# A change to a kernel

A Trainium2 kernel in raw Bass. Each change is traced through the code before it is run; then its result is given, and at the end why.

## The inputs

From the reference program:

~~~python
D_MODEL = 1024
BATCH = 1
SEQ = 128
DEPTH = 2
DEC_BATCH = 1
DEC_SEQ = 128
PAST_LEN = 128
GRID_W = 64
EPS = 1e-6
MIN_GATE = 1e-30
ROPE_BASE = 10000.0
Q_BLOCK = 128
H_DA = 8
DA_QK = 32
DA_V = 64
H_RET = 4
RET_DK = 64
RET_DV = 64
RET_CHUNK = 64
H_HG = 4
HG_DK = 64
HG_DV = 64
HG_CHUNK = 16
D_DA_QK = H_DA * 2 * DA_QK
D_DA_V = H_DA * DA_V
D_RET_QK = H_RET * RET_DK
D_RET_V = H_RET * RET_DV
D_HG_K = H_HG * HG_DK
D_HG_V = H_HG * HG_DV
IN_SPLITS = (D_DA_QK, D_DA_QK, D_DA_V,
             D_RET_QK, D_RET_QK, D_RET_V, D_RET_V,
             D_HG_K, D_HG_K, D_HG_K, D_HG_V, D_HG_V)
D_IN = 2 * D_DA_QK + D_DA_V + 2 * D_RET_QK + 2 * D_RET_V + 3 * D_HG_K + 2 * D_HG_V
D_MIX = D_DA_V + D_RET_V + D_HG_V
N_EXPERTS = 16
N_GROUPS = 4
EXPERTS_PER_GROUP = 4
TOP_K = 2
D_EXPERT = 512
MASKED_SCORE = -2.0
kernel_name = "hybrid_diffusion_prefix_step"
~~~

The reference program's inputs, by name, type and shape:

~~~text
x_prompt: float32 [1, 128, 1024]
x_sample: float32 [1, 128, 1024]
cache_k: float32 [1, 2, 128, 8, 2, 32]
cache_v: float32 [1, 2, 128, 8, 64]
state_ret: float32 [1, 2, 2, 4, 64, 64]
state_hgrn: float32 [1, 2, 2, 4, 64, 64]
c: float32 [1, 1024]
c_ctx: float32 [1024]
w_in: float32 [2, 1024, 3840]
w_out: float32 [2, 1024, 1024]
w_ada: float32 [2, 1024, 6144]
b_ada: float32 [2, 6144]
norm_mix: float32 [2, 1024]
norm_ffn: float32 [2, 1024]
da_qnorm: float32 [2, 32]
da_knorm: float32 [2, 32]
da_lambda: float32 [2, 4, 32]
da_subln: float32 [2, 64]
ret_decay: float32 [2, 2, 4]
ret_norm: float32 [2, 64]
hg_lb: float32 [2, 256]
hg_norm: float32 [2, 64]
w_router: float32 [1024, 16]
router_bias: float32 [16]
w_gate: float32 [2, 16, 1024, 512]
w_up: float32 [2, 16, 1024, 512]
w_down: float32 [2, 16, 512, 1024]
~~~

## The kernel

This version passes the check below. Parts that the changes do not touch are left out, as marked.

~~~python
import itertools
import math
from contextlib import ExitStack
import numpy as np
import concourse.bass as bass
from concourse import mybir
from concourse.alu_op_type import AluOpType as ALU
P = 128
D = 1024
KC = D // P
L = 2
NG = 2
# ... lines 13 to 15 left out
NE, DE = 16, 512
# ... lines 17 to 28 left out
KH = KC // 2
BLK = 512
# ... lines 31 to 39 left out
N_TOK = 2560
LN_LOW = 2.0 ** -60
GRID_W = 64
def host_constants():
# ... lines 44 to 59 left out
    rows = P // GRID_W
# ... lines 61 to 101 left out
class Counts:
# ... lines 103 to 105 left out
        self.last = None
# ... lines 107 to 115 left out
    def before(self, sem, l=None):
        return self.value(sem, f"L{self.l if l is None else l}", 0)
    def of(self, *label, l=None):
        return self.sem(self.find(label, l)[0])
    def at(self, *label, l=None):
        return self.value(*self.find(label, l))
    def makes(self, *label):
        self.last = (label[0], *self.led.made(label[0], label))
        return self.sem(label[0])
    def last_value(self):
        return self.value(*self.last)
    def claim(self, b):
        where, n = self.led.made(f"bank{b}_claim")
        t = self.led.totals
        for w in SECTIONS:
            t[(f"bank{b}_free", w)] = t.get((f"bank{b}_full", w), 0)
        return self.value(f"bank{b}_free", where, n - 1)
    def fills(self, b, *label):
        self.led.made(f"bank{b}_full", label)
        return self.sem(f"bank{b}_full")
    def freed(self, read, *label):
        sem, where, n = self.find(read)
        sem = sem.replace("_full", "_free")
        if label:
            self.led.found[((where, self.led.turn) if where[0] == "T" else where, *label)] = (sem, where, n)
        self.last = (sem, where, n)
        return self.sem(sem)
    def bank(self, *read):
        return int(self.find(read)[0][4])
# ... lines 145 to 150 left out
def build(nc, io, known, final=False):
# ... lines 152 to 158 left out
    with ExitStack() as ctx:
        sems = {}
        def S(name):
            if name not in sems:
                sems[name] = ctx.enter_context(nc.semaphore(name))
            return sems[name]
        def sb(name, *shape):
            return ctx.enter_context(nc.sbuf_tensor(name, [P, *shape], f32))
        ps = ctx.enter_context(nc.psum_tensor("ps", [P, 8, BLK], f32))
        ring = sb("ring", RING, KH, BLK)
        x = sb("x", NG, D)
        proj = sb("proj", NG, N_TOK)
        xs = sb("xs", NG, D)
        hnT = sb("hnT", KC, NG * P)
        modX, modG = sb("modX", BLK), sb("modG", BLK)
        modTs = sb("modT", L, 4, KC, NG)
        C = {}
# ... lines 176 to 199 left out
        wrt, rbias = C["wrt"].rearrange("p (k e) -> p k e", k=KC), C["rbias"]
# ... lines 201 to 207 left out
        stat = sb("stat", NG, 64)
        sq, t1, nsq = sb("sq", D), sb("t1", D), sb("nsq", BLK)
# ... lines 210 to 224 left out
        gt, seatno = sb("gt", NG, NE), sb("seatno", NG, NE)
# ... lines 226 to 231 left out
        rt = sb("rt", 14, NG, NE)
        pf = proj[:].rearrange("p g n -> p (g n)")
        ge, gs, act = (pf[:, i * BLK:(i + 1) * BLK] for i in range(3))
        actT = pf[:, 3 * BLK:4 * BLK].rearrange("p (k s) -> p k s", k=KE)
        xT = pf[:, 4 * BLK:6 * BLK].rearrange("p (k s) -> p k s", k=KC)
        ys = pf[:, 6 * BLK:8 * BLK].rearrange("p (h n) -> p h n", h=2)
        by_group = lambda a: a.rearrange("p (g s) -> p g s", g=NG)
        seat, seatG, picked_token, seatT1 = (by_group(pf[:, 4 * D + i * NG * P:4 * D + (i + 1) * NG * P]) for i in range(4))
        seatT = (by_group(part(modX, 0, NG * P)), seatT1, by_group(part(modX, NG * P, NG * P)))
        gathered_rows = (sq[:].rearrange("p (k q) -> p k q", k=KC), t1[:].rearrange("p (k q) -> p k q", k=KC))
# ... lines 242 to 247 stand in the diff
        zeros = zero[:].bitcast(mybir.dt.bfloat16)
        def flat_slot(s):
            if s < RING:
                return ring[:, s].rearrange("p k n -> p (k n)")
            return (eP[:, 1], wT[:].rearrange("p a n -> p (a n)"), home_qc[:], home_ra[:], home_kd[:])[s - RING]
        kept = {"e0": eP[:, 0], "e1": eP[:, 1], "wT": flat_slot(HOME["wT"]), "kc": home_kc[:], "es": home_es[:],
                "hn": hnT[:].rearrange("p k t -> p (k t)"), "xy": xy[:].rearrange("p a h t -> p (a h t)"), "fa": fa[:]}
        def by_k(s, n):
            return flat_slot(s)[:, 0:KH * n].rearrange("p (k n) -> p k n", n=n)
        def tok(g):
            return slice(g * P, (g + 1) * P)
# ... lines 259 to 272 left out
        w_ada = ap["w_ada"].rearrange("l (p k) (v n) -> p l k v n", k=KC, n=D)
# ... lines 274 to 285 left out
        def _(sp):
# ... lines 287 to 291 left out
            def load(dst_cols, src, s=None):
# ... lines 293 to 300 left out
                sp.dma_start(dst_cols(s), src).then_inc(S(f"slot{s}_loaded"), 16)
# ... lines 302 to 372 left out
        def _(pe):
# ... lines 374 to 376 left out
            def mm(*a, **k):
                ins = nc.tensor.matmul(*a, **k)
                return ins
            def pay(ins):
                if owed:
                    s = owed.pop(0)
                    ins.then_inc(S(f"{s}_spent" if s in KEPT else f"slot{s}_used"), 1)
                return ins
# ... lines 385 to 390 left out
            def sweep(out, lhs, rhs, n, free_group=False):
                for k in range(n):
                    last = mm(out, lhs(k), rhs(k), start=(k == 0), stop=(k == n - 1), skip_group_check=free_group)
                    if k < n - 1:
                        pay(last)
                return last
            def step_pattern(i, d):
                return C["tri"][:, (2 * i + d) * P:(2 * i + d + 1) * P]
            def bank_of_transposes(label, sources, b=None):
                if b is None:
                    b = (0, 3)[n_tr[0] % 2]
                    n_tr[0] += 1
                pe.wait_ge(S(f"bank{b}_free"), c.claim(b))
                for i, src in enumerate(sources):
                    last = nc.tensor.transpose(ps[:, b, i * P:(i + 1) * P], src, C["ident"][:])
                    if i < len(sources) - 1:
                        pay(last)
                last.then_inc(c.fills(b, *label), 1)
            def transposed(stage, rows, g, banks=(None, None)):
                pe.wait_ge(c.of(rows, g), c.at(rows, g))
# ... lines 411 to 413 left out
            def stream_zeros(b, n):
                for _ in range(n):
                    mm(ps[:, b, :], zeros[:, 0:P], zeros[:, 0:BLK], start=True, stop=True, skip_group_check=True)
            def claim_for_norm():
                b = (0, 3)[n_tr[0] % 2]
                n_tr[0] += 1
                pe.wait_ge(S(f"bank{b}_free"), c.claim(b))
                return b
            def normalized_group(stage, factors, g, ahead=None, first=None):
                xv = xs[:, g].rearrange("p (k q) -> p k q", k=KC)
                for h in range(2):
                    b = claim_for_norm() if h or first is None else first
                    if not h and ahead is not None:
                        ahead(b)
                    pe.wait_ge(c.of(factors, g, h), c.at(factors, g, h))
                    for k in range(KH):
                        last = nc.tensor.transpose(ps[:, b, k * P:(k + 1) * P], xv[:, KH * h + k, :], C["ident"][:])
                        if k < KH - 1:
                            pay(last)
                    last.then_inc(c.fills(b, stage + "T", g, h), 1)
            def copied_group(stage, g):
                for h in range(2):
                    pe.wait_ge(c.of(stage + "S", g, h), c.at(stage + "S", g, h))
# ... lines 437 to 440 left out
            def ada_step(l, what, k):
                b = 1
                if k == 0:
                    pe.wait_ge(S(f"bank{b}_free"), c.claim(b))
# ... lines 445 to 451 left out
                if k == KC - 1:
                    last.then_inc(c.fills(b, "ada", l, what), 1)
# ... lines 454 to 458 left out
            for l in range(L):
# ... lines 460 to 462 left out
                def modulation_by_feature(l, norm, b=0):
                    pe.wait_ge(c.of("modX", l, norm), c.at("modX", l, norm))
                    pe.wait_ge(S(f"bank{b}_free"), c.claim(b))
# ... lines 466 to 469 left out
                    last.then_inc(c.fills(b, "modT", l, norm), 1)
# ... lines 471 to 490 left out
                def next_bank():
                    b = next(turn_of_banks)
                    pe.wait_ge(S(f"bank{b}_free"), c.claim(b))
                    return b
                def by_head(name, p, ss):
# ... lines 496 to 504 left out
                    last.then_inc(c.fills(b, "projP", name, p), 1)
                    if p:
                        owed.extend(ss)
                def by_head_and_group(name, p, ss, b):
# ... lines 509 to 521 left out
                    last.then_inc(c.fills(b, "projP", name, p), 1)
                def queries_by_head_pair(ss):
# ... lines 524 to 529 left out
                    last.then_inc(c.fills(b, "projP", "q"), 1)
                    owed.extend(ss)
                def by_head_pair(a, hp, ss, b=None):
# ... lines 533 to 538 left out
                    if hp:
                        last.then_inc(c.fills(b, "projP", "r", a), 1)
# ... lines 541 to 543 left out
                def by_token(name, g, half, ss, b=None):
# ... lines 545 to 549 left out
                    if half:
                        last.then_inc(c.fills(b, "projP", name, g), 1)
# ... lines 552 to 554 left out
                def diagonal(g):
                    pe.wait_ge(c.of("hq"), c.at("hq"))
                    b = 4 + 2 * g
                    pe.wait_ge(S(f"bank{b}_free"), c.claim(b))
                    for h in range(HR):
                        last = mm(ps[:, b, h * P:(h + 1) * P], X[:, h, tok(g)], Y[:, h, tok(g)], start=True, stop=True)
                    last.then_inc(c.fills(b, "hD", g), 1)
                def level(g, lv):
                    b = 4 + 2 * g
                    for r in range(2):
                        pe.wait_ge(S(f"bank{b + r}_free"), c.claim(b + r))
                    pe.wait_ge(c.of("hX", g, lv), c.at("hX", g, lv))
                    pe.wait_ge(c.of("hY", g, lv), c.at("hY", g, lv))
                    for h in range(HR):
                        for r, (keys, queries) in enumerate(((X, Y), (Y, X))):
# ... lines 570 to 573 left out
                            if h == HR - 1:
                                last.then_inc(c.fills(b + r, "hS", g, lv, r), 1)
                            else:
                                pay(last)
                def hg_values(g):
# ... lines 579 to 588 left out
                    last.then_inc(c.fills(b, "ho", g), 1)
# ... lines 590 to 592 left out
                def end_state(i, name, vals):
                    b = 2
                    pe.wait_ge(S(f"bank{b}_free"), c.claim(b))
# ... lines 596 to 598 left out
                    last.then_inc(c.fills(b, name + "state"), 1)
# ... lines 600 to 603 left out
                def da_scores(g, p):
                    nk, nm = 1 + g, 4 // (1 + g)
                    for j in range(4):
                        pe.wait_ge(S(f"bank{4 + j}_free"), c.claim(4 + j))
# ... lines 608 to 611 left out
                    for mi in range(nm):
                        m = p * nm + mi
                        for j in range(4):
# ... lines 615 to 617 left out
                            if mi == nm - 1:
                                last.then_inc(c.fills(4 + j, "score", g, p, j), 1)
# ... lines 620 to 625 left out
                def da_values(g, p):
# ... lines 627 to 637 left out
                    last.then_inc(c.fills(b, "dao", g, p), 1)
                def ret_scores(g):
                    for hl in range(2):
                        pe.wait_ge(S(f"bank{4 + 2 * g + hl}_free"), c.claim(4 + 2 * g + hl))
                    pe.wait_ge(c.of("projS", "r", 0), c.at("projS", "r", 0))
                    pe.wait_ge(c.of("projS", "r", 1), c.at("projS", "r", 1))
                    for hp in range(2):
                        for hl in range(2):
                            q = slice(64 * hl, 64 * hl + 64)
                            last = mm(ps[:, 4 + 2 * g + hl, hp * P:(hp + 1) * P], rkT[q, hp, tok(g)], rqT[q, hp, tok(g)], start=True, stop=True)
                            if hp:
                                last.then_inc(c.fills(4 + 2 * g + hl, "rS", g, hl), 1)
                def ret_values(g):
# ... lines 651 to 661 left out
                    last.then_inc(c.fills(b, "ro", g), 1)
# ... lines 663 to 721 left out
                bank_of_transposes(("ctxkT", 1), [ctxk[:, m * P:(m + 1) * P] for m in range(4)], next(turn_of_banks))
# ... lines 723 to 738 left out
                da_values(1, 0)
                by_token("s", 0, 1, ss, b)
                modulation_by_feature(l, 1, next(turn_of_banks))
                da_weights(1, 1)
                bank_of_transposes(("rkd",), [rkT[:, hp, tok(0)] for hp in range(2)], next(turn_of_banks))
                b = by_token("s", 1, 0, ss)
                ret_values(0)
                by_token("s", 1, 1, ss, b)
                ada_behind("s")
# ... lines 748 to 759 stand in the diff
                out_slots = [[slot(), slot()]]
                copied_group("mix", 0)
                out_of(0, 0)
                out_of(1, 0)
                transposed("mix", "mixed", 1)
                end_state(0, "r", T_RV)
                out_slots.append([slot(), slot()])
                out_of(2, 0)
                out_of(3, 0)
                copied_group("mix", 1)
                out_of(0, 1)
                out_of(1, 1)
# ... lines 772 to 793 stand in the diff
                stream_zeros(2, 9 if l else 7)
                pe.wait_ge(c.of("picks", 0), c.at("picks", 0))
                picked = rt[:, 13]
                mm(ps[:, 2, 0:NG * NE], step_pattern(1, 1), picked.rearrange("p g e -> p (g e)"), start=True, stop=False, skip_group_check=True)
                mm(ps[:, 2, NE:2 * NE], C["ones"][:], picked[:, 0], start=False, stop=True, skip_group_check=True)
                for g in range(NG):
                    last = mm(ps[:, 2, 2 * NE:3 * NE], C["ones"][:], picked[:, g], start=(g == 0), stop=(g == 1), skip_group_check=True)
                last.then_inc(c.fills(2, "ahead"), 1)
                for g in range(NG):
                    for h in range(2):
                        pe.wait_ge(c.of("rowsS", g, h), c.at("rowsS", g, h))
                pe.wait_ge(S("bank0_free"), c.claim(0))
                stream_zeros(0, 5)
                mm(ps[:, 0, :], zeros[:, 0:P], zeros[:, 0:BLK], start=True, stop=True).then_inc(c.fills(0, "idle"), 1)
                mm(ps[:, 0, :], zeros[:, 0:P], zeros[:, 0:BLK], start=True, stop=True).then_inc(S("bank0_free"), 1)
                pe.wait_ge(S("rounds"), l + 2)
                c.cum[l + 1] = count_of_rounds(pe, l + 1)
                with pe.Fori(c.cum[l], c.cum[l + 1]) as r:
# ... lines 812 to 814 left out
                    def gather():
                        led.turn = 0
                        pe.wait_ge(c.of("seat", 0), c.at("seat", 0))
                        for half in range(2):
                            pe.wait_ge(S(f"bank{half}_free"), c.claim(half))
                            for k in range(KH):
                                for g in range(NG):
                                    last = mm(ps[:, half, k * P:(k + 1) * P], rows[:, g, KH * half + k, :], seat[:, g, :], start=(g == 0), stop=(g == 1))
                                    if not (k == KH - 1 and g):
                                        pay(last)
                            last.then_inc(c.fills(half, "xT", half), 1)
                    def scatter(t, h):
# ... lines 827 to 829 left out
                        for g in range(NG):
                            pay(mm(ps[:, 4 + 2 * g + h, :], seatT[t % 3][:, g, :], ys[:, h, :], start=False, stop=False, skip_group_check=True))
# ... lines 832 to 845 left out
                    for t in range(TURNS):
                        led.turn = t
                        for i in range(2):
                            pe.wait_ge(S(f"bank{2 + i}_free"), c.claim(2 + i))
# ... lines 850 to 865 left out
                            last.then_inc(c.fills(2 + i, "gu", i), 1)
# ... lines 867 to 877 left out
                        for h in range(2):
                            pe.wait_ge(S(f"bank{2 + h}_free"), c.claim(2 + h))
                        for half in range(2):
# ... lines 881 to 886 left out
                            for h in range(2):
# ... lines 888 to 895 left out
                                if half:
                                    last.then_inc(c.fills(2 + h, "yP", h), 1)
# ... lines 898 to 909 left out
                for b in range(4, 8):
                    pe.sem_inc(c.fills(b, "y", b - 4), 1)
            assert not owed
        @block.vector
        def _(dve):
            c = Counts(led, S)
            led.where = "start"
            tt, ts, stt = v.tensor_tensor, v.tensor_scalar, v.scalar_tensor_tensor
            step = ["dve_step"]
            def st(ins, *label):
                ins.then_inc(c.makes(*(label or (step[0],))), 1)
                dve.wait_ge(S(c.last[0]), c.last_value())
# ... lines 922 to 939 left out
            for l in range(L):
                c.l = l
                led.where = f"L{l}"
                modT = modTs[:, l]
                def normed(stage, g):
                    dve.wait_ge(c.of(stage + "r", g), c.at(stage + "r", g))
# ... lines 946 to 948 left out
                def modulation_by_feature(l, norm):
                    dve.wait_ge(c.of("modT", l, norm), c.at("modT", l, norm))
# ... lines 951 to 956 left out
                    ins.then_inc(c.freed(("modT", l, norm)), 1)
                    dve.wait_ge(S(c.last[0]), c.last_value())
# ... lines 959 to 962 left out
                def shifted(stage, a, halves):
                    dve.wait_ge(c.of("modS", l, a, l=l - (a == 0)), c.at("modS", l, a, l=l - (a == 0)))
                    for g, h in halves:
                        dve.wait_ge(c.of(stage + "T", g, h), c.at(stage + "T", g, h))
                        b = c.bank(stage + "T", g, h)
                        for k in range(4):
                            kc = 4 * h + k
                            ins = ts(hnT[:, kc, tok(g)], ps[:, b, k * P:(k + 1) * P], modT[:, 2 * a + 1, kc, one(g)], modT[:, 2 * a, kc, one(g)], ALU.mult, ALU.add)
                        ins.then_inc(c.freed((stage + "T", g, h), stage + "S", g, h), 1)
                        dve.wait_ge(S(c.last[0]), c.last_value())
                if l == 0:
                    for h in range(2):
                        dve.wait_ge(c.of("hn1T", 0, h), c.at("hn1T", 0, h))
                        b = c.bank("hn1T", 0, h)
                        v.tensor_copy(hnT[:, KH * h:KH * (h + 1), 0:P], ps[:, b].rearrange("p (k t) -> p k t", k=KH)).then_inc(c.freed(("hn1T", 0, h)), 1)
                        dve.wait_ge(S(c.last[0]), c.last_value())
# ... lines 979 to 1028 left out
                def gates(p):
# ... lines 1030 to 1032 left out
                    ts(E, ps[:, b], -80.0, None, ALU.max).then_inc(c.freed(("projP", "f", p), "zc", p), 1)
                    dve.wait_ge(S(c.last[0]), c.last_value())
# ... lines 1035 to 1046 left out
                def queries():
# ... lines 1048 to 1052 left out
                    for to, at in ((Y, 0), (X, 64)):
                        for hl in range(2):
                            q = slice(64 * hl, 64 * hl + 64)
                            ins = tt(to[at:at + 64].rearrange("p (hp hl) t -> p hl hp t", hl=2)[:, hl], dhd(ps[q, b]), dhd(E[q]), ALU.mult)
                            if to is X and hl:
                                ins.then_inc(c.freed(("projP", "q"), "hq"), 1)
                                dve.wait_ge(S(c.last[0]), c.last_value())
# ... lines 1060 to 1071 left out
                def evac_block(name, g=0):
                    dve.wait_ge(c.of("projP", name, g), c.at("projP", name, g))
                    b = c.bank("projP", name, g)
                    v.tensor_copy(proj[:, g, T_OF[name]:T_OF[name] + BLK], ps[:, b]).then_inc(c.freed(("projP", name, g), "projS", name, g), 1)
                    dve.wait_ge(S(c.last[0]), c.last_value())
                def weights(g, p):
                    s = eslot(g, p)
                    for i in range(2):
                        dve.wait_ge(c.of("wPT", g, p, i), c.at("wPT", g, p, i))
                        v.tensor_copy(wT[:, s, i * BLK:(i + 1) * BLK], ps[:, c.bank("wPT", g, p, i)]).then_inc(c.freed(("wPT", g, p, i), "wT", g, p, i), 1)
                        dve.wait_ge(S(c.last[0]), c.last_value())
                def hg_keys():
                    dve.wait_ge(c.of("hkd"), c.at("hkd"))
                    v.tensor_copy(kd[:, 1].rearrange("p h n -> p (h n)"), ps[:, c.bank("hkd")]).then_inc(c.freed(("hkd",), "hkdS"), 1)
                    dve.wait_ge(S(c.last[0]), c.last_value())
                def diagonal(g):
# ... lines 1088 to 1090 left out
                    tt(A[:, g], ps[:, b].rearrange("p (h t) -> p h t", h=HR), C["ident"][:].rearrange("p (o t) -> p o t", o=1).broadcast_to([P, HR, P]), ALU.mult).then_inc(c.freed(("hD", g)), 1)
                    dve.wait_ge(S(c.last[0]), c.last_value())
                def level(g, lv):
# ... lines 1094 to 1100 left out
                    for r in range(2):
# ... lines 1102 to 1105 left out
                        v.copy_predicated(out=half_blocks(A[:, g], lv, 1 - r), mask=mask, data=ps[:, bank, 0:256].rearrange("p (h n b) -> p h n b", h=HR, b=b)).then_inc(c.freed(("hS", g, lv, r), *lab), 1)
                        dve.wait_ge(S(c.last[0]), c.last_value())
# ... lines 1108 to 1137 left out
                def group_norm(read, n, w, g, at, base):
# ... lines 1139 to 1145 left out
                    tt(out, ps[:, b, 0:m].rearrange("p (h d) -> p h d", h=n), sums.rearrange("p (h o) -> p h o", o=1).broadcast_to([P, n, 64]), ALU.mult).then_inc(c.freed(read), 1)
                    dve.wait_ge(S(c.last[0]), c.last_value())
# ... lines 1148 to 1157 left out
                def query_columns(g):
                    dve.wait_ge(c.of("daqT", g), c.at("daqT", g))
                    v.tensor_copy(qT[:, g], ps[:, c.bank("daqT", g)].rearrange("p (m t) -> p m t", m=4)).then_inc(c.freed(("daqT", g), "qT", g), 1)
                    dve.wait_ge(S(c.last[0]), c.last_value())
# ... lines 1162 to 1184 left out
                def ret_decayed(g):
                    for hl in range(2):
# ... lines 1187 to 1189 left out
                        tt(pick(rA[:, g]), ps[:, 4 + 2 * g + hl, 0:256].rearrange("p (h t) -> p h t", h=2), pick(decT[:]), ALU.mult).then_inc(c.freed(("rS", g, hl), *lab), 1)
                        dve.wait_ge(S(c.last[0]), c.last_value())
# ... lines 1192 to 1232 left out
                st(tt(rqi[:], rqT[:, :, tok(1)].rearrange("p (o h) t -> p o h t", o=1).broadcast_to([P, 2, 2, P]), decin[:], ALU.mult), "rqi", 1)
# ... lines 1234 to 1245 left out
                tt(kd[:, 0].rearrange("p h (r d) -> p h r d", r=2), ps[:, c.bank("rkd"), 0:256].rearrange("p (h o d) -> p h o d", h=HR, o=1).broadcast_to([P, HR, 2, DR]), decend[:].rearrange("p h (r o) -> p h r o", o=1).broadcast_to([P, HR, 2, DR]), ALU.mult).then_inc(c.freed(("rkd",), "rkdS"), 1)
                dve.wait_ge(S(c.last[0]), c.last_value())
                swish("rg", T_RG, (0,))
                gated_norm("ro", rnorm, 0, 24, 512, T_RG, "mixed", 0)
                swish("rg", T_RG, (1,))
                def mixed_columns(g):
                    dve.wait_ge(c.of("mixT", g, 0), c.at("mixT", g, 0))
                    v.tensor_copy(hnT[:, 0:KH, tok(g)], ps[:, c.bank("mixT", g, 0)].rearrange("p (k t) -> p k t", k=KH)).then_inc(c.freed(("mixT", g, 0), "mixS", g, 0), 1)
                    dve.wait_ge(S(c.last[0]), c.last_value())
                da_norm(1, 1)
# ... lines 1256 to 1261 stand in the diff
                    dve.wait_ge(c.of("out", n, g), c.at("out", n, g))
                    tt(t1[:, 0:256], ps[:, 4 + 2 * (n % 2) + g, 0:256], gbuf1[:, g, sl], ALU.mult).then_inc(c.freed(("out", n, g)), 1)
                    dve.wait_ge(S(c.last[0]), c.last_value())
                    lab = ("x1", g) if n == 3 else ("x1_begun", g) if n == 2 else ()
                    st(tt(x[:, g, sl], x[:, g, sl], t1[:, 0:256], ALU.add), *lab)
                for n in range(4):
                    first_residual(n, 0)
                first_residual(0, 1)
                normed("xn2", 0)
                first_residual(1, 1)
                shifted("hn2", 1, ((0, 0),))
# ... lines 1273 to 1280 stand in the diff
                st(ts(rt[:, 3], rt[:, 3], 1.0, None, ALU.add))
                st(v.reciprocal(sc, rt[:, 3]))
                st(tt(sel, sc, rbias[:].rearrange("p (o e) -> p o e", o=1).broadcast_to([P, NG, NE]), ALU.add))
                four = sel.rearrange("p g (q m) -> p (g q) m", m=4)
                sums = rt[:, 3:5].rearrange("p i g e -> p (i g e)")[:, 0:6 * 4 * NG].rearrange("p (q m) -> p q m", m=6)
                st(tt(sums[:, :, 0:4].rearrange("p q (i j) -> p q i j", i=2), four[:, :, 0:2].rearrange("p q (i o) -> p q i o", o=1).broadcast_to([P, 4 * NG, 2, 2]),
                      four[:, :, 2:4].rearrange("p q (o j) -> p q o j", o=1).broadcast_to([P, 4 * NG, 2, 2]), ALU.add))
                st(tt(sums[:, :, 4:6], four[:, :, 0:4:2], four[:, :, 1:4:2], ALU.add))
                st(red(rt[:, 5, :, 0:4], sums.rearrange("p (g q) m -> p g q m", g=NG), ALU.max))
                def first_best(vals, rank, n, pick, tmp):
                    m = stat[:, 0, 0:NG]
                    bc = lambda a: a.rearrange("p (g o) -> p g o", o=1).broadcast_to([P, NG, n])
                    st(red(m, vals, ALU.max))
                    st(tt(tmp, vals, bc(m), ALU.is_equal))
                    st(tt(tmp, tmp, C[rank][:].rearrange("p (o e) -> p o e", o=1).broadcast_to([P, NG, n]), ALU.mult))
                    st(red(m, tmp, ALU.max))
                    st(tt(pick, tmp, bc(m), ALU.is_equal))
                first_best(rt[:, 5, :, 0:4], "rank4", 4, rt[:, 6, :, 0:4], rt[:, 7, :, 0:4])
                grp = rt[:, 6, :, 0:4].rearrange("p g (q o) -> p g q o", o=1).broadcast_to([P, NG, 4, 4])
                st(ts(rt[:, 8, :, 0:4], rt[:, 6, :, 0:4], 2.0, -2.0, ALU.mult, ALU.add))
                st(tt(G4(rt[:, 9]), G4(sel), grp, ALU.mult))
                st(tt(G4(rt[:, 9]), G4(rt[:, 9]), rt[:, 8, :, 0:4].rearrange("p g (q o) -> p g q o", o=1).broadcast_to([P, NG, 4, 4]), ALU.add))
                first_best(rt[:, 9], "rank16", NE, rt[:, 10], rt[:, 11])
                st(stt(out=rt[:, 9], in0=rt[:, 10], scalar=-1e30, in1=rt[:, 9], op0=ALU.mult, op1=ALU.add))
                first_best(rt[:, 9], "rank16", NE, rt[:, 12], rt[:, 11])
                st(tt(rt[:, 13], rt[:, 10], rt[:, 12], ALU.add), "picks", 0)
                st(tt(rt[:, 10], rt[:, 13], sc, ALU.mult))
                st(red(stat[:, 0, 0:NG], rt[:, 10]))
                st(v.reciprocal(stat[:, 0, 2:4], stat[:, 0, 0:NG]))
                st(tt(gt[:], rt[:, 10], stat[:, 0, 2:4].rearrange("p (g o) -> p g o", o=1).broadcast_to([P, NG, NE]), ALU.mult))
                st(ts(rt[:, 9], rt[:, 13], -FAR, FAR, ALU.mult, ALU.add))
                dve.wait_ge(c.of("ahead"), c.at("ahead"))
                st(tt(seatno[:], rt[:, 9], ps[:, 2, 0:NG * NE].rearrange("p (g e) -> p g e", g=NG), ALU.add))
                red(need[:, 0:1], ps[:, 2, 2 * NE:3 * NE], ALU.max).then_inc(c.freed(("ahead",)), 1)
                dve.wait_ge(S(c.last[0]), c.last_value())
                n_over = NG * P // SLOTS
                st(tt(need[:, 1:1 + n_over], C["over"][:], need[:, 0:1].broadcast_to([P, n_over]), ALU.is_lt))
# ... lines 1318 to 1336 left out
                with dve.Fori(c.cum[l], c.cum[l + 1]) as r:
# ... lines 1338 to 1355 left out
                    v.tensor_copy(seatT[1], by_group(both[:, NG * P:2 * NG * P])).then_inc(c.freed(("seatT",), "seatTs"), 1)
                    dve.wait_ge(S(c.last[0]), c.last_value())
                    for t in range(TURNS):
# ... lines 1359 to 1362 left out
                        if t == TURNS - 1:
                            ts(seatno[:], seatno[:], -float(SLOTS), None, ALU.add).then_inc(S("later_seats"), 1)
# ... lines 1365 to 1369 left out
                        tt(gs, ps[:, 2], ge, ALU.mult).then_inc(c.freed(("gu", 0)), 1)
                        dve.wait_ge(S(c.last[0]), c.last_value())
                        dve.wait_ge(c.of("gu", 1), c.at("gu", 1))
                        tt(act, ps[:, 3], gs, ALU.mult).then_inc(c.freed(("gu", 1), "act"), 1)
                        dve.wait_ge(S(c.last[0]), c.last_value())
                        if t + 2 < TURNS:
# ... lines 1376 to 1378 left out
                            v.tensor_copy(seatT[(t + 2) % 3], by_group(ps[:, 1, 0:NG * P])).then_inc(c.freed(("seatT",), "seatTs"), 1)
                            dve.wait_ge(S(c.last[0]), c.last_value())
                            led.turn = t
                        dve.wait_ge(c.of("yP", 1), c.at("yP", 1))
                        v.tensor_copy(ys[:, 1], ps[:, 3]).then_inc(c.freed(("yP", 1), "ys", 1), 1)
                        dve.wait_ge(S(c.last[0]), c.last_value())
# ... lines 1385 to 1387 left out
                for g in range(NG):
                    for h, to in enumerate((first_product[g], nsq[:])):
                        sums = f"round_sums{max(2 * g + h, 1)}"
                        dve.wait_ge(S(sums), c.value(sums, f"A{l}", 0))
                        tt(to, ps[:, 4 + 2 * g + h], gbuf2[:, g, h * BLK:(h + 1) * BLK], ALU.mult).then_inc(c.freed(("y", 2 * g + h), "x2p", g, h), 1)
                        dve.wait_ge(S(c.last[0]), c.last_value())
                    st(tt(x[:, g, BLK:D], x[:, g, BLK:D], nsq[:], ALU.add), "x2", g)
        @block.scalar
        def _(acte):
            c = Counts(led, S)
            led.where = "start"
            def st(ins, *label):
                ins.then_inc(c.makes(*(label or (step[0],))), 1)
                acte.wait_ge(S(c.last[0]), c.last_value())
            act_ = nc.scalar.activation
            step = ["act_step"]
            def ex_(out, in_, scale=1.0, **k):
                return act_(out, in_, AF.Exp, scale=scale, **k)
            def rstd(g, cols_, n, label):
                a = stat[:, g, cols_]
                st(act_(a, a, AF.Ln, bias=epsc[:, 0:1], scale=1.0 / n))
                st(ex_(a, a, -0.5), *label)
            def evac(read, out, *label, fn=None):
                acte.wait_ge(c.of(*read), c.at(*read))
                b = c.bank(*read)
                src = ps[:, b]
                (nc.scalar.copy(out, src) if fn is None else fn(src)).then_inc(c.freed(read, *label), 1)
                acte.wait_ge(S(c.last[0]), c.last_value())
# ... lines 1416 to 1420 left out
            st(ex_(sile[:].rearrange("p g k -> p (g k)"), condT[:].rearrange("p g k -> p (g k)"), -1.0), "sile", 0)
            led.found[(led.where, "sile")] = led.found[(led.where, "sile", 0)]
            acte.wait_ge(c.of("begin_dma"), c.at("begin_dma"))
            for l in range(L):
                c.l = l
                led.where = f"L{l}"
                modT = modTs[:, l]
                def squares(stage):
                    for g in range(NG):
                        acte.wait_ge(S("x2"), c.before("x2") - (NG - 1 - g if l else 0))
                        if l:
# ... lines 1432 to 1442 stand in the diff
                    st(ex_(stat[:, g, 2:3], stat[:, g, 2:3], -0.5), "xn2r", g)
                def store(dst, src, name="stored"):
                    acte.dma_start(dst, src).then_inc(S(name), 16)
                    led.made(name, (name,), 16)
                squares("xn1")
                acte.wait_ge(S("stored"), c.before("stored"))
                if l:
                    acte.wait_ge(S("stored_state"), c.before("stored_state"))
                def modulation(l, what, norm):
# ... lines 1452 to 1460 stand in the diff
                            kc = 4 * h + k
                            ins = act_(hnT[:, kc, P:2 * P], ps[:, b, k * P:(k + 1) * P], AF.Identity, bias=modT[:, 2 * a, kc, 1:2], scale=modT[:, 2 * a + 1, kc, 1:2])
                        ins.then_inc(c.freed((stage + "T", 1, h), stage + "S", 1, h), 1)
                        acte.wait_ge(S(c.last[0]), c.last_value())
                if l == 0:
                    for h in range(2):
                        evac(("hn1T", 1, h), None, fn=lambda src: nc.scalar.copy(hnT[:, KH * h:KH * (h + 1), P:2 * P], src.rearrange("p (k t) -> p k t", k=KH)))
                    modulation(0, "x", 0)
                    acte.wait_ge(c.of("modS", 0, 0), c.at("modS", 0, 0))
                    for k in range(KC):
                        ins = act_(hnT[:, k, P:2 * P], hnT[:, k, P:2 * P], AF.Identity, bias=modT[:, 0, k, 1:2], scale=modT[:, 1, k, 1:2])
# ... lines 1472 to 1474 left out
                    for l_ in range(L):
                        st(ex_(lbin[:, l_], lbt[:, l_]), "lbe", l_)
                    led.found[(led.where, "lbe")] = led.found[(led.where, "lbe", L - 1)]
                else:
                    shifted("hn1", 0)
                def gate_rows(l):
                    if l:
                        acte.wait_ge(c.of("gates_out", l=0), c.at("gates_out", l=0))
                    evac(("ada", l, "g"), modG[:], "gate_rows", l)
                def layer_constants():
# ... lines 1485 to 1488 left out
                    st(ex_(lam[:, 2:4], lam[:, 0:2]), "lamexp", 0)
                    led.found[(led.where, "lamexp")] = led.found[(led.where, "lamexp", 0)]
                    st(ex_(rdec[:], rdec[:]), "rdec", 0)
# ... lines 1492 to 1494 left out
                    for d in range(2):
                        for h in range(HR):
                            lab = ("decT", 0) if (d and h == HR - 1) else ()
                            st(ex_(t1[:, h * P:(h + 1) * P] if d else decT[:, h], C["dist"][:, d * P:(d + 1) * P], rdec[:, d * HR + h:d * HR + h + 1]), *lab)
# ... lines 1499 to 1525 left out
                def exponentials(g, p):
# ... lines 1527 to 1529 left out
                    for j in range(4):
# ... lines 1531 to 1534 left out
                        ins.then_inc(c.freed(("score", g, p, j), *lab), 1)
                        acte.wait_ge(S(c.last[0]), c.last_value())
# ... lines 1537 to 1547 left out
                for p in range(2):
                    acte.wait_ge(c.of("zc", p), c.at("zc", p))
                    st(ex_(e2[:, p], e2[:, p], -1.0), "ze", p)
                acte.wait_ge(c.of("projP", "q"), c.at("projP", "q"))
                acte.wait_ge(c.of("hk", 0), c.at("hk", 0))
                st(ex_(e2[:, 0], ps[:, c.bank("projP", "q")], -1.0), "qe", 0)
# ... lines 1554 to 1563 left out
                evac(("dakT", 0), kTs[:].rearrange("p m t -> p (m t)"), "kT", 0)
# ... lines 1565 to 1568 left out
                evac(("dakT", 1), None, "kT", 1, fn=lambda src: nc.scalar.copy(cT[:, :, 0, :], src.rearrange("p (m t) -> p m t", m=4)))
                evac(("ctxkT", 1), None, "kTc", 1, fn=lambda src: nc.scalar.copy(cT[:, :, 1, :], src.rearrange("p (m t) -> p m t", m=4)))
# ... lines 1571 to 1577 left out
                acte.wait_ge(c.of("projS", "v", 0), c.at("projS", "v", 0))
                store(ap["o_k"][0].rearrange("l t h r d -> t l (h r d)")[:, one(l)].rearrange("t l n -> t (l n)"), proj[:, 0, T_K:T_K + BLK])
                store(ap["o_v"][0].rearrange("l t h d -> t l (h d)")[:, one(l)].rearrange("t l n -> t (l n)"), proj[:, 0, T_V:T_V + BLK])
                weights(1, 1)
                swish("rg", "s", T_RG, (0,))
                squares_of(HR, 24, "ro", 0)
                acte.wait_ge(c.of("projP", "s", 1), c.at("projP", "s", 1))
                st(ex_(swish_of["rg"][:, 1], ps[:, c.bank("projP", "s", 1), 256:512], -1.0), "rg", 1)
                evac_block("s")
# ... lines 1587 to 1592 stand in the diff
                mixed_columns(1)
                end_state(0, "r")
# ... lines 1595 to 1606 stand in the diff
                c.cum[l + 1] = count_of_rounds(acte, l + 1)
                with acte.Fori(c.cum[l], c.cum[l + 1]) as r:
                    c.t = r
                    led.where = f"T{l}"
                    step[0] = "act_turn"
                    def gathered(t):
                        led.turn = t
                        for half in range(2):
                            evac(("xT", half), None, "xTs", half, fn=lambda src: nc.scalar.copy(xT[:, KH * half:KH * (half + 1), :], src.rearrange("p (k s) -> p k s", k=KH)))
                    gathered(0)
                    for t in range(TURNS):
                        led.turn = t
                        acte.wait_ge(c.of("gu", 0), c.at("gu", 0))
                        st(ex_(ge, ps[:, 2], -1.0), "gexp")
                        evac(("actT",), None, "actTs", fn=lambda src: nc.scalar.copy(actT, src.rearrange("p (k s) -> p k s", k=KE)))
# ... lines 1622 to 1624 left out
                        evac(("yP", 0), ys[:, 0], "ys", 0)
# ... lines 1626 to 1628 left out
            for g, name in enumerate(("o_yp", "o_ys")):
# ... lines 1630 to 1635 left out
        def _(pool):
# ... lines 1637 to 1639 left out
            for name, lot in (("cond_dma", [(condT[:], ap["cond"])]),
                              ("begin_dma", [(x[:, 0], ap["x_prompt"][0]), (x[:, 1], ap["x_sample"][0]), (C["begin"][:], ap["begin"])]),
                              ("mod_dma", [(mods[:], ap["mods"])])):
                for dst, src in lot:
                    pool.dma_start(dst, src).then_inc(S(name), 16)
                led.made(name, (name,), 16 * len(lot))
            def put(ins, *label):
                ins.then_inc(c.makes(*label), 1)
                pool.wait_ge(S(c.last[0]), c.last_value())
            def gate_rows(l, a, buf, name):
                for g in range(NG):
                    pool.dma_start(buf[:, g, :], gates_out[l, a, g:g + 1].broadcast_to([P, D])).then_inc(S(name), 16)
# ... lines 1652 to 1683 left out
            for l in range(L):
# ... lines 1685 to 1700 left out
                for dst, src in loads:
                    pool.dma_start(dst, src).then_inc(S("params"), 16)
# ... lines 1703 to 1726 left out
                for a in range(2):
                    for h in range(2):
                        row = 32 * (2 * a + h)
                        pool.dma_start(modG[row:row + NG, :], ap["b_ada"][one(l), (2 + 3 * a) * D + h * BLK:(2 + 3 * a) * D + (h + 1) * BLK].broadcast_to([NG, BLK]), accum_op=ALU.add).then_inc(S("bias"), 16)
# ... lines 1731 to 1766 left out
def laid_out(inputs):
    halves = lambda a, k: a.reshape(*a.shape[:-2], 2, k, P, a.shape[-1]).swapaxes(-3, -2)
# ... lines 1769 to 1802 left out
~~~

## The check

Each version is built for the chip and then run in the instruction-level simulator with its race detector on. The run must end, and the outputs must be finite and agree with the reference within bounds. A version can fail by a data race, a semaphore race, a deadlock, NaN or inf, wrong values, a read of memory that it has not written, or a refusal by the build. The simulator fills memory that was never written with NaN and refuses most reads of bytes that still belong to an earlier tile.

## Change 1, to the kernel above

~~~diff
--- before.py
+++ after.py
@@ -242,6 +242,9 @@
         rows = xs[:].rearrange("p g (k q) -> p g k q", k=KC)
         gbuf1 = xy[:].rearrange("p a h t -> p a (h t)")
         gbuf2 = eP[:].rearrange("p a n -> p (a n)")[:, 0:NG * D].rearrange("p (g n) -> p g n", g=NG)
+        x_columns = proj[:, 1, 0:D].rearrange("p (k t) -> p k t", k=KC)
+        router_scaled = proj[:, 1, D:D + KC * NE].rearrange("p (k e) -> p k e", k=KC)
+        router_shift = proj[:, 1, D + KC * NE:D + (KC + 1) * NE]
         swish_of = {"gg": sq[:, 0:BLK].rearrange("p (g n) -> p g n", g=NG), "rg": sq[:, BLK:D].rearrange("p (g n) -> p g n", g=NG)}
         zero = sb("zero", BLK // 2)
         first_product = (t1[:, 0:BLK], t1[:, BLK:D])
@@ -748,12 +751,20 @@
                 da_values(1, 1)
                 ret_values(1)
                 transposed("mix", "mixed", 0, (6, 7))
+                b = next_bank()
+                pe.wait_ge(c.of("modS", l, 1), c.at("modS", l, 1))
+                sweep(ps[:, b, 0:NE], lambda k: modTs[:, l, 2, k, 1:2].broadcast_to([P, P]), lambda k: wrt[:, k, :], KC).then_inc(c.fills(b, "router_shift"), 1)
                 ada_steps(len(LATER[l]))
-                def out_of(n, g):
+                def out_of(n, g, between=None):
                     ss = out_slots[n // 2]
                     b = 4 + 2 * (n % 2) + g
                     pe.wait_ge(S(f"bank{b}_free"), c.claim(b))
-                    last = sweep(ps[:, b, 0:256], lambda k: hnT[:, k, tok(g)], lambda k: by_k(ss[k // KH], BLK)[:, k % KH, 256 * (n % 2):256 * (n % 2 + 1)], KC)
+                    for k in range(KC):
+                        if k == KH and between is not None:
+                            between()
+                        last = mm(ps[:, b, 0:256], hnT[:, k, tok(g)], by_k(ss[k // KH], BLK)[:, k % KH, 256 * (n % 2):256 * (n % 2 + 1)], start=(k == 0), stop=(k == KC - 1))
+                        if k < KC - 1:
+                            pay(last)
                     last.then_inc(c.fills(b, "out", n, g), 1)
                     if g and n % 2:
                         owed.extend(ss)
@@ -772,22 +783,34 @@
                 normalized_group("hn2", "xn2", 0)
                 end_state(1, "h", T_GI)
                 out_of(2, 1)
-                out_of(3, 1)
-                def scores(g):
-                    copied_group("hn2", g)
-                    return sweep(ps[:, 2, g * NE:(g + 1) * NE], lambda k: hnT[:, k, tok(g)], lambda k: wrt[:, k, :], KC)
+                xk = x[:, 1].rearrange("p (k q) -> p k q", k=KC)
+                def first_columns():
+                    pe.wait_ge(c.of("x1_begun", 1), c.at("x1_begun", 1))
+                    bank_of_transposes(("xcol", 0), [xk[:, k, :] for k in range(0, 4)])
+                    bank_of_transposes(("xcol", 1), [xk[:, k, :] for k in range(4, 6)])
+                out_of(3, 1, first_columns)
                 pe.wait_ge(S("bank2_free"), c.claim(2))
-                scores(0)
-                normalized_group("hn2", "xn2", 1, lambda b: stream_zeros(b, 9))
+                copied_group("hn2", 0)
+                sweep(ps[:, 2, 0:NE], lambda k: hnT[:, k, tok(0)], lambda k: wrt[:, k, :], KC)
+                pe.wait_ge(c.of("x1", 1), c.at("x1", 1))
+                bank_of_transposes(("xcol", 2), [xk[:, k, :] for k in range(6, 8)])
+                pe.wait_ge(c.of("router_scaled"), c.at("router_scaled"))
+                for k in range(KC):
+                    if k in (0, 4, 6):
+                        pe.wait_ge(c.of("xcolS", k // 3), c.at("xcolS", k // 3))
+                    last = mm(ps[:, 2, NE:2 * NE], x_columns[:, k, :], router_scaled[:, k, :], start=(k == 0), stop=(k == KC - 1))
+                last.then_inc(c.fills(2, "router"), 1)
+                normalized_group("hn2", "xn2", 1)
                 for b in range(4, 8):
                     pe.wait_ge(S(f"bank{b}_free"), c.claim(b))
                     mm(ps[:, b, :], zeros[:, 0:P], zeros[:, 0:BLK], start=True, stop=False, skip_group_check=True)
-                scores(1).then_inc(c.fills(2, "router"), 1)
-                def row_bank(g, h):
-                    bank_of_transposes(("rows", g, h), [hnT[:, 4 * h + k, g * P:(g + 1) * P] for k in range(4)])
+                def row_bank(g, h, b=None):
+                    bank_of_transposes(("rows", g, h), [hnT[:, 4 * h + k, g * P:(g + 1) * P] for k in range(4)], b)
                 for h in range(2):
-                    for g in range(NG):
-                        row_bank(g, h)
+                    row_bank(0, h, 1 + h)
+                copied_group("hn2", 1)
+                for h in range(2):
+                    row_bank(1, h)
                 if l + 1 < L:
                     modulation_by_feature(l + 1, 0, 3)
                 pe.wait_ge(S("bank2_free"), c.claim(2))
@@ -1256,6 +1279,7 @@
                 mixed_columns(0)
                 gated_norm("ro", rnorm, 1, 24, 512, T_RG, "mixed", 1)
                 mixed_columns(1)
+                st(tt(router_scaled, wrt, modT[:, 3, :, 1:2].broadcast_to([P, KC, NE]), ALU.mult), "router_scaled")
                 def first_residual(n, g):
                     sl = slice(n * 256, (n + 1) * 256)
                     dve.wait_ge(c.of("gate1"), c.at("gate1"))
@@ -1273,8 +1297,13 @@
                 first_residual(2, 1)
                 shifted("hn2", 1, ((0, 1),))
                 first_residual(3, 1)
+                dve.wait_ge(c.of("xcol", 2), c.at("xcol", 2))
+                v.tensor_copy(x_columns[:, 6:8, :], ps[:, c.bank("xcol", 2), 0:2 * P].rearrange("p (k t) -> p k t", k=2)).then_inc(c.freed(("xcol", 2), "xcolS", 2), 1)
+                dve.wait_ge(S(c.last[0]), c.last_value())
                 normed("xn2", 1)
-                shifted("hn2", 1, ((1, 0),))
+                dve.wait_ge(c.of("router_shiftS"), c.at("router_shiftS"))
+                dve.wait_ge(c.of("router"), c.at("router"))
+                st(stt(out=rt[:, 4, 1], in0=ps[:, 2, NE:2 * NE], scalar=stat[:, 1, 2:3], in1=router_shift, op0=ALU.mult, op1=ALU.add), "logits")
                 G4 = lambda a: a.rearrange("p g (q e) -> p g q e", e=4)
                 dve.wait_ge(c.of("rexp"), c.at("rexp"))
                 sc, sel = rt[:, 1], rt[:, 2]
@@ -1432,11 +1461,13 @@
                             acte.wait_ge(S("x2a"), c.before("x2a") - (NG - 1 - g))
                         st(act_(sq[:], x[:, g], AF.Square, accum_out=stat[:, g, 2:3]))
                         rstd(g, slice(2, 3), D, (stage + "r", g))
-                def squares_in_parts(g):
+                def squares_in_parts(g, between=None):
                     most = 3 * D // 4
                     acte.wait_ge(c.of("x1_begun", g), c.at("x1_begun", g))
                     st(act_(sq[:, 0:most], x[:, g, 0:most], AF.Square, accum_out=stat[:, g, 3:4]))
                     st(act_(stat[:, g, 3:4], stat[:, g, 3:4], AF.Identity, bias=epsc[:, 0:1], scale=1.0 / D))
+                    if between is not None:
+                        between()
                     acte.wait_ge(c.of("x1", g), c.at("x1", g))
                     st(act_(sq[:, most:D], x[:, g, most:D], AF.Square, accum_out=stat[:, g, 2:3]))
                     st(act_(stat[:, g, 2:3], stat[:, g, 2:3], AF.Ln, bias=stat[:, g, 3:4], scale=1.0 / D))
@@ -1452,9 +1483,9 @@
                     if l and not norm:
                         acte.wait_ge(c.of("modT", 0, 1), c.at("modT", 0, 1))
                     evac(("ada", l, what), modX[:], "modX", l, norm)
-                def shifted(stage, a):
+                def shifted(stage, a, halves=(1,)):
                     acte.wait_ge(c.of("modS", l, a, l=l - (a == 0)), c.at("modS", l, a, l=l - (a == 0)))
-                    for h in (1,):
+                    for h in halves:
                         acte.wait_ge(c.of(stage + "T", 1, h), c.at(stage + "T", 1, h))
                         b = c.bank(stage + "T", 1, h)
                         for k in range(4):
@@ -1587,6 +1618,7 @@
                 squares_of(4, 20, "dao", 1, 1)
                 squares_begun(HR, "ro", 1)
                 mixed_columns(0)
+                evac(("router_shift",), None, "router_shiftS", fn=lambda src: nc.scalar.copy(router_shift, src[:, 0:NE]))
                 squares_ended(HR, 24, "ro", 1)
                 if not l:
                     modulation(l + 1, "x", 0)
@@ -1595,12 +1627,19 @@
                 store_state(0, "o_ret")
                 squares_in_parts(0)
                 end_state(1, "h")
-                squares_in_parts(1)
-                shifted("hn2", 1)
-                evac(("router",), None, "rexp", fn=lambda src: ex_(rt[:, 3].rearrange("p g e -> p (g e)"), src[:, 0:NG * NE], -1.0))
+                def first_columns():
+                    for i, (lo, hi) in enumerate(((0, 4), (4, 6))):
+                        evac(("xcol", i), None, "xcolS", i, fn=lambda src: nc.scalar.copy(x_columns[:, lo:hi, :], src[:, 0:P * (hi - lo)].rearrange("p (k t) -> p k t", k=hi - lo)))
+                squares_in_parts(1, first_columns)
+                acte.wait_ge(c.of("router"), c.at("router"))
+                st(ex_(rt[:, 3, 0], ps[:, 2, 0:NE], -1.0))
+                acte.wait_ge(c.of("logits"), c.at("logits"))
+                ex_(rt[:, 3, 1], rt[:, 4, 1], -1.0).then_inc(c.freed(("router",), "rexp"), 1)
+                acte.wait_ge(S(c.last[0]), c.last_value())
+                shifted("hn2", 1, (0, 1))
                 acte.wait_ge(c.of("stored"), c.at("stored"))
-                for h in range(2):
-                    for g in range(NG):
+                for g in range(NG):
+                    for h in range(2):
                         evac(("rows", g, h), xs[:, g, h * BLK:(h + 1) * BLK], "rowsS", g, h)
                 store_state(1, "o_hg", "stored_state")
                 acte.wait_ge(S("rounds"), l + 2)
~~~

### Trace

1. The hunks, in order.
- 242: views `x_columns` (`proj[:, 1, 0:1024]`), `router_scaled` (1024:1152) and `router_shift` (1152:1168).
- 748, PE: a `next_bank()` sweep of `modTs[:, l, 2, k, 1:2]` broadcast against `wrt`, filling "router_shift". `out_of` gains a `between` hook at k = 4.
- 772, PE: transposes of `x[:, 1]` ("xcol" 0 to 2, banks 0/3). Group 1's router matmul reads `x_columns` and `router_scaled` into bank 2. `normalized_group("hn2", "xn2", 1)` moves later, and group 0's row banks use banks 1 and 2.
- 1256, DVE: writes `router_scaled`.
- 1273, DVE: evacuates xcol 2, forms "logits" in `rt[:, 4, 1]` from bank 2, and drops `shifted("hn2", 1, ((1, 0),))`.
- 1432 and 1452, ACT: `between` and `halves` parameters.
- 1587, ACT: evacuates router_shift.
- 1595, ACT: evacuates xcol 0 and 1, splits the exponential in two, shifts both halves, and puts g outermost in the row loop.

2. The arithmetic. The old logit is the sum over features of (x·r·scale + shift)·w. That equals r·Σ x·(scale·w) + Σ shift·w. `shifted` with a = 1 uses `modT[:, 3]` as scale and `modT[:, 2]` as shift, and the new lines use 3 and 2 with column `1:2`. `xk` and `xv` share the split `p (k q)`. `stat[:, 1, 2:3]` is r, which `normed("xn2", 1)` awaits through "xn2r". This assumes `normed` multiplies by r alone; lines 946 to 948 are left out. The printed part agrees.

3. Do the views overwrite live `proj` data? The views cover 1168 of 2560 columns of group 1. The T_ offsets are left out.
- ACT writes `router_shift` after PE's `da_values(1, 1)` and `ret_values(1)`. The fill comes from later matmuls, and matmuls complete in program order.
- DVE's `gated_norm("ro", rnorm, 1, 24, 512, T_RG, ...)` can still read `proj` at T_RG then. Whether T_RG covers 1152:1168 is not printed.
- DVE writes `router_scaled` after its own group 1 norms, each closed by a wait.
- `x_columns` is written after "x1_begun" 1, and PE's `end_state` calls precede the transposes.
- In `pf` the views are columns 2560 to 3728, inside `xT` (2048:3072) and `ys` (3072:4096). Those are written only in the rounds, which follow "picks", hence "rexp", hence "logits" and "router".
This stays open only on the unseen offsets.

4. Bank 2 is where two engines now read one fill. PE ends with `last.then_inc(c.fills(2, "router"), 1)`.
- DVE runs `dve.wait_ge(c.of("router"), ...)`, then `stt(... in0=ps[:, 2, NE:2 * NE] ...)`, columns 16:32, all 128 partitions.
- ACT runs `acte.wait_ge(c.of("router"), ...)`, then `ex_(rt[:, 3, 0], ps[:, 2, 0:NE], -1.0)`, columns 0:16, all 128 partitions.

Does anything order these two reads? ACT's wait on "logits" stands after its PSUM read. It guards only the second exponential, which reads SBUF. DVE's waits before its read are "xcol" 2, "xn2r" 1 and "router_shiftS". ACT makes the last two before it reaches its bank 2 read. DVE's wait on "rexp" comes after the `stt`.

Both engines are therefore released by the same `bank2_full` value, in layer 0 and again in layer 1. The Trainium skill, PSUM — Partial Sum Buffer, states that two different engines on one bank and quadrant at once raise a collision error. It includes a ScalarE read with a VectorE read, and disjoint columns of the bank.

5. Does the passing code order such pairs, or merely tolerate them?
- For "gu" 0, ACT reads `ps[:, 2]` with label "gexp", and DVE's `tt(gs, ps[:, 2], ge, ...)` consumes `ge`. Its waits (lines 1365 to 1369) are left out, but the data dependence demands ordering.
- For "projP", "q", ACT makes "qe" and DVE reads `E` together with the bank, the same chain.
- In the old router step ACT alone read bank 2.
The new pair has no such chain, because `rt[:, 3, 0]` is not an input of the `stt`. The finding of step 4 stands.

6. The free count of bank 2. One fill "router" gets one free, on ACT's second exponential. That comes after `st` on the first exponential and after the wait on "logits". So `row_bank(0, 1, 2)` claims bank 2 only when both readers are done, and the counts balance.

7. Accumulation flags. Group 0's sweep into 0:16 ends before group 1's `start=(k == 0)` clears the bank's bits, and its data stays in place. In `out_of(3, 1)` the bank is 4 + 2 + 1 = 7. The transposes inside the open group go to banks 0 and 3, leaving bank 7's bits alone.

8. A cycle of waits?
- PE at k = 4 of `out_of(3, 1)` needs "x1_begun" 1. DVE makes it in `first_residual(2, 1)` from "out" 2, 1, which is already filled.
- The claims for xcol 0 and 1 need hn2T (0, 0) and (0, 1) freed. DVE's `shifted` calls do that before `first_residual(3, 1)`.
- ACT evacuates xcol 0 and 1 before waiting on "x1" 1, so xcol 2 can claim its bank.
- `k // 3` for k = 0, 4, 6 gives 0, 1, 2, matching the labels.
- Columns written by n = 0 to 2 are 0:768, chunks 0 to 5, which match `range(0, 4)` and `range(4, 6)`.
- Afterwards ACT does "rexp", shifts (1, 0) and (1, 1), then rows (0, 0), (0, 1), (1, 0), (1, 1). PE fills them in that order.
- ACT's router_shift evacuation precedes `squares_ended`. PE's fill needs "modS" l, 1 and a rotating bank, whose order is left out.
No printed cycle appears.

9. Alternation of banks 0 and 3. Three uses are added and two removed, so the parity of `n_tr` shifts. Each use claims through `c.claim(b)` and readers use `c.bank`. DVE and ACT both free banks 0 and 3, but each claim waits for the previous free, so a bank's increments stay ordered.

10. Operands. The `stt` takes one PSUM tensor input. The stationary operand broadcasts with step 0 along the free dimension and keeps its partitions in dimension 0. The Trainium skill does not say whether the build accepts step 0 there, so a refusal is possible but not shown. DVE reads `modT[:, 3]`, which is made under "modS" l, 1. PE waited on it before the mix transposes of group 1, which DVE awaits in `mixed_columns(1)`. `rt[:, 4, 1]` is overwritten by `sums` only after "rexp".

11. Weighing. The unordered ACT and DVE reads of bank 2 follow from printed lines and hold on every schedule, first in layer 0. A build refusal of the broadcast operand, or an overlap at T_RG, would come earlier but rests on unseen rules and offsets. The forecast is a PSUM bank conflict on bank 2, with the reservation that a detector tracking only bytes would let two reads pass.

Verdict before the run: it fails with a data race (chance of passing: 36 in 100).

### Result

The version failed with a data race.

~~~text
PsumBankConflict: PSUM bank conflict (core 0): DVE READ(ps) and the earlier Activation READ(ps) both use PSUM bank 2, partitions 0-31, and nothing orders them: the earlier instruction is Activation instruction #136 and engine DVE is only synchronized with Activation instructions through #135.
Prior Instruction I-7607 : ACT Activation wait:S[bank2_full]>=16 out=[dt.float32@rt_set+96:[[448, 128], [1, 16]]] in=[dt.float32@ps_set+1024:[[4096, 128], [1, 16]], 0, -1, 0] func=ActivationFunctionType.Exp  update:S[act_step]++1
Current Instruction I-5431 : DVE TensorScalarPtr wait:S[bank2_full]>=16 out=[dt.float32@rt_set+144:[[448, 128], [1, 16]]] in=[dt.float32@ps_set+1040:[[4096, 128], [1, 16]], dt.float32@stat_set+66:[[128, 128], [1, 1]], dt.float32@proj_set+3712:[[5120, 128], [1, 16]]] op0=AluOpType.mult reverse0=False op1=AluOpType.add reverse1=False apply_transpose=False is_tensor_scalar_addr=False is_scalar_tensor_tensor=True is_tensor_tensor_scan=False negate_second_output=False  update:S[logits]++1
~~~

## Trying a fix

Step 4 found it: I-7607 is ACT's `ex_(rt[:, 3, 0], ...)`, #136, and I-5431 the `stt`; both wait only for bank2_full 16. A repair can order the reads. Moving ACT's "logits" wait above its first read does so without another semaphore.

~~~diff
--- before.py
+++ after.py
@@ -1633,6 +1633,6 @@
                 squares_in_parts(1, first_columns)
                 acte.wait_ge(c.of("router"), c.at("router"))
+                acte.wait_ge(c.of("logits"), c.at("logits"))
                 st(ex_(rt[:, 3, 0], ps[:, 2, 0:NE], -1.0))
-                acte.wait_ge(c.of("logits"), c.at("logits"))
                 ex_(rt[:, 3, 1], rt[:, 4, 1], -1.0).then_inc(c.freed(("router",), "rexp"), 1)
                 acte.wait_ge(S(c.last[0]), c.last_value())
~~~

ACT now reads bank 2 only after the `stt` has completed, in both layers. No wait cycle follows: "logits" needs from ACT only "xcolS", "xn2r" and "router_shiftS", all made earlier in its stream. No increment is added, and the bank is still freed once, after both readers. What remains is a fault that the first one hid, in the reordered row banks, in the reused `proj` columns of layer 1, or in the values; the printed lines show none. Chance of passing: 77 in 100.

The patched version passed the check.

The run confirms that both reads of bank 2 are ordered in the simulator; the patched version was not run on a chip. The patch cures the fault and keeps the whole change. It gives up the overlap of ACT's first exponential with DVE's `normed` and `stt`. The forecast's "needs from ACT only" is false: "logits" also rests on ACT's `"modX"`, made earlier too. A label on ACT's first exponential, awaited by DVE before the `stt`, would order the same two reads the other way round; that was not run.

## Why change 1 failed

The deciding rule is in the Trainium skill, PSUM — Partial Sum Buffer: two engines on one bank and quadrant at once collide, reads against reads and disjoint columns included. Before the change ACT alone read this fill, through `evac(("router",), ...)`.

A run on a chip would be at risk whenever the two reads overlap in time: the skill page reports status 1004 and mostly wrong read data (not run for this kernel).

The trace in hindsight. Step 4 decided it. Step 10 is false in "`rt[:, 4, 1]` is overwritten by `sums`": `sums` spans 6 × 4 × 2 = 48 elements from `rt[:, 3]`, so 32 of `rt[:, 3]` and 16 of `rt[:, 4, 0]`; `rt[:, 4, 1]` starts at 48. The message settles step 11's reservation: the detector tracks banks. The build accepted the step-0 stationary operand. The patched version leaves the three views where they were and passed, so the T_RG doubt raised no failure in the simulator. Steps 2, 3, 5 and 8 rested partly on left-out lines, and step 11's "first in layer 0" is likely but not named by the message.

To carry over. When a change splits the reading of one PSUM fill between ScalarE and VectorE, check that waits, direct or through another engine, order the two reads, or that the reads touch different banks or different 32-partition quadrants. A shared wait on the producer and disjoint columns do not keep them apart.
